# A change to a kernel

A Trainium2 kernel in raw Bass. Each change is traced through the code before it is run; then its result is given, and at the end why.

## The inputs

From the reference program:

~~~python
D_MODEL = 2048
BATCH = 1
SEQ = 256
DEPTH = 1
CHUNK = 64
EPS = 1e-6
SSM_EXPAND = 2
D_INNER = SSM_EXPAND * D_MODEL
SSM_HEAD_DIM = 64
SSM_HEADS = D_INNER // SSM_HEAD_DIM
SSM_GROUPS = 8
SSM_HPG = SSM_HEADS // SSM_GROUPS
SSM_STATE = 128
SSM_CONV = 4
CONV_DIM = D_INNER + 2 * SSM_GROUPS * SSM_STATE
ATTN_HEAD_DIM = 128
ATTN_Q_HEADS = 16
ATTN_KV_HEADS = 4
ATTN_QPK = ATTN_Q_HEADS // ATTN_KV_HEADS
ATTN_SCALE = ATTN_HEAD_DIM ** -0.5
IDX_HEADS = 16
IDX_HEAD_DIM = 64
IDX_SCALE = (IDX_HEAD_DIM ** -0.5) * (IDX_HEADS ** -0.5)
TOPK_MAX = 256
Q_BLOCK = 128
N_BRANCHES = 2
D_FF = 2 * D_MODEL
FFN_CONV = 3
IN_SPLITS = (D_INNER, CONV_DIM, SSM_HEADS,
             ATTN_Q_HEADS * ATTN_HEAD_DIM, ATTN_KV_HEADS * ATTN_HEAD_DIM, ATTN_KV_HEADS * ATTN_HEAD_DIM,
             IDX_HEADS * IDX_HEAD_DIM, IDX_HEAD_DIM, IDX_HEADS,
             N_BRANCHES * D_MODEL)
D_IN_PROJ = sum(IN_SPLITS)
kernel_name = "hybrid_ssd_dsa_gated_sandwich"
def setup_inputs(seed: int = 0) -> dict:
    key = jax.random.key(seed)
    ks = jax.random.split(key, 24)
    f32 = jnp.float32
    nrm = lambda k, shape, fan_in: jax.random.normal(k, shape, f32) * (fan_in ** -0.5)
    gain = lambda k: 1.0 + 0.02 * jax.random.normal(k, (DEPTH, D_MODEL), f32)
    dt0 = jnp.exp(jax.random.uniform(ks[9], (DEPTH, SSM_HEADS), f32) * (math.log(0.1) - math.log(0.001)) + math.log(0.001))
    dt_bias = dt0 + jnp.log(-jnp.expm1(-dt0))
    a_log = jnp.log(jax.random.uniform(ks[10], (DEPTH, SSM_HEADS), f32, 1.0, 16.0))
    return {
        "x": jax.random.normal(ks[0], (BATCH, SEQ, D_MODEL), f32),
        "norm_mix_pre": gain(ks[1]),
        "norm_mix_post": gain(ks[2]),
        "norm_ffn_pre": gain(ks[3]),
        "norm_ffn_post": gain(ks[4]),
        "w_in": nrm(ks[5], (DEPTH, D_MODEL, D_IN_PROJ), D_MODEL),
        "b_gate": 0.01 * jax.random.normal(ks[6], (DEPTH, N_BRANCHES * D_MODEL), f32),
        "conv_xbc_w": nrm(ks[7], (DEPTH, SSM_CONV, CONV_DIM), SSM_CONV),
        "conv_xbc_b": 0.01 * jax.random.normal(ks[8], (DEPTH, CONV_DIM), f32),
        "dt_bias": dt_bias,
        "a_log": a_log,
        "d_skip": 1.0 + 0.02 * jax.random.normal(ks[11], (DEPTH, SSM_HEADS), f32),
        "ssm_norm": 1.0 + 0.02 * jax.random.normal(ks[12], (DEPTH, D_INNER), f32),
        "w_ssm_out": nrm(ks[13], (DEPTH, D_INNER, D_MODEL), D_INNER),
        "w_attn_out": nrm(ks[14], (DEPTH, ATTN_Q_HEADS * ATTN_HEAD_DIM, D_MODEL), ATTN_Q_HEADS * ATTN_HEAD_DIM),
        "w_mix_out": nrm(ks[15], (DEPTH, D_MODEL, D_MODEL), D_MODEL),
        "w_up": nrm(ks[16], (DEPTH, D_MODEL, 2 * D_FF), D_MODEL),
        "conv_ffn_w": nrm(ks[17], (DEPTH, FFN_CONV, 2 * D_FF), FFN_CONV),
        "conv_ffn_b": 0.01 * jax.random.normal(ks[18], (DEPTH, 2 * D_FF), f32),
        "w_down": nrm(ks[19], (DEPTH, D_FF, D_MODEL), D_FF),
    }
def setup_inputs(seed=0):
    import zlib
    import numpy as np
    out = dict(_drawn_inputs(seed))
    spreads = {}
    factors = {'norm_mix_post': 3.354,
     'norm_ffn_pre': 3.55,
     'norm_ffn_post': 4.975,
     'b_gate': 8.0,
     'conv_xbc_b': 5.074,
     'd_skip': 5.215,
     'ssm_norm': 3.513,
     'conv_ffn_b': 7.095}
    for name, (base, spread) in spreads.items():
        noise = np.random.default_rng([zlib.crc32(name.encode()), seed]).standard_normal(out[name].shape)
        drawn = base * np.exp(spread * noise) if base else spread * noise
        out[name] = __import__('jax').numpy.asarray(drawn.astype(out[name].dtype))
    for name, factor in factors.items():
        out[name] = (out[name] * factor).astype(out[name].dtype)
    return out
~~~

## The kernel

This version passes the check below. Parts that the changes do not touch are left out, as marked.

~~~python
from contextlib import ExitStack
import concourse.bass as bass
from concourse import mybir
F32 = mybir.dt.float32
F32R = mybir.dt.float32r
BF16 = mybir.dt.bfloat16
ALU = mybir.AluOpType
ACT = mybir.ActivationFunctionType
AXIS = mybir.AxisListType
P = 128
T = 256
D = 2048
KT = D // P
D_INNER, D_FF = 4096, 4096
GROUPS, HPG, HEAD, STATE = 8, 8, 64, 128
HEADS = GROUPS * HPG
GX = D_INNER // GROUPS // P
QH, KVH = 16, 4
IDXH = 16
TOPK = 64
EPS = 1e-6
ATTN_SCALE = float(P) ** -0.5
IDX_SCALE = (64.0 ** -0.5) * (16.0 ** -0.5)
NONE = -1e30
TAKEN = -3e38
# ... lines 26 to 29 left out
DT0 = C0 + GROUPS * STATE
Q0 = DT0 + HEADS
K0 = Q0 + QH * P
V0 = K0 + KVH * P
QI0 = V0 + KVH * P
KI0 = QI0 + IDXH * 64
GATE0 = KI0 + 64 + IDXH
PAR = {}
# ... lines 38 to 40 left out
    PAR[_name] = _at
    _at += _n
PAR_ROWS = _at
PAR["skip"] = 5 * P
PAR_COLS = 5 * P + 32
HALF, TILE = {}, {}
_h = _t = 0
for _name, _halves, _tiles in (("Q", 136, 34), ("S", 320, 80), ("G", 128, 32), ("O", 192, 32), ("M", 64, 8),
                               ("U", 256, 64), ("D", 128, 8)):
    HALF[_name], TILE[_name] = _h, _t
    _h += _halves
# ... lines 52 to 62 stand in the diff
    def __init__(self, eng, sem):
        self.eng, self.sem, self.n, self.shift, self.per = eng, sem, 0, 0, 0
    def link(self, ins):
        ins.then_inc(self.sem, 1)
        self.n += 1
        return self.n
    def linked(self, mark=None):
        self.eng.wait_ge(self.sem, (self.n if mark is None else mark) + self.shift)
    def enter(self, i, first, per):
        self.start, self.per, self.shift = self.n, per, (i - first) * per
# ... lines 73 to 75 left out
def build(nc, x, norm_mix_pre, norm_mix_post, norm_ffn_pre, norm_ffn_post, w_in, b_gate, conv_xbc_w,
# ... lines 77 to 79 left out
    with ctx:
        def sem(name):
            return ctx.enter_context(nc.semaphore(name))
        ARENA = 207 * 1024 + 512
        base = (nc.sbuf_base + 63) // 64 * 64
        ctx.enter_context(nc.sbuf_tensor("arena", [P, ARENA // 4], F32))
        K = 1024
        def place(name, shape, dt, at):
            size = 2 if dt == BF16 else 4
            for s in shape[1:]:
                size *= s
            at = (at + 31) // 32 * 32
            assert at + size <= ARENA, name
            return nc.alloc_sbuf_tensor_at(name, shape, dt, offset=base + at), at + size
        RH, RY, RO, RG = 0, 32 * K, 96 * K, 128 * K
        RR = 160 * K
        raw, at = place("raw", [P, 4, 4, 256], F32, RR)
        w_hi, at = place("w_hi", [P, 4, 2, 256], F32R, at)
        w_lo, at = place("w_lo", [P, 4, 2, 256], F32R, at)
        tmp, at = place("tmp", [P, 2, T], F32, at)
        par, at = place("par", [P, PAR_COLS], F32, at)
        ident, at = place("ident", [P, P], F32, at)
        ones, at = place("ones", [P, P], F32, at)
        tri, at = place("tri", [P, P], F32, at)
        eps, at = place("eps", [P, 8], F32, at)
        stat, at = place("stat", [P, 3, 16], F32, at)
        mt_b, _ = place("mt_b", [P, 2, 3 * P], F32, at)
        sq, at = place("sq", [P, 2, T], F32, at)
        sq_sum, at = place("sq_sum", [P, T], F32, at)
        rms, at = place("rms", [P, T], F32, at)
        rstd, at = place("rstd", [P, T], F32, at)
        yn, at = place("yn", [P, 2, T], F32, at)
        h_s, _ = place("h_s", [P, KT, 2 * T], F32R, RH)
        y_s, _ = place("y_s", [P, 32, 2 * T], F32R, RY)
        y_raw, _ = place("y_raw", [P, 32, T], F32, RY + 32 * K)
        o_s, _ = place("o_s", [P, KT, 2 * T], F32R, RO)
        q_t, _ = place("q_t", [P, KT, T], F32, RO + 16 * K)
        out_t, _ = place("out_t", [P, 2, D], F32, RO)
# ... lines 118 to 127 stand in the diff
        mix_junk, at = place("mix_junk", [P, WIDE], F32, at)
        diag2, _ = place("diag2", [P, 2, P], F32, at)
        ffn_gain, at = place("ffn_gain", [P, D], F32, RH + 16 * K)
        ffn_junk, _ = place("ffn_junk", [P, WIDE], F32, at)
        k_idx, at = place("k_idx", [P, T], F32, RY + 48 * K)
        dt_w, at = place("dt_w", [P, T], F32, at)
        dtv, at = place("dtv", [64, 9, T], F32, at)
        cs, at = place("cs", [64, T], F32, at)
        assert at <= RY + 64 * K
        small, at = place("small", [64, 4], F32, RY + 20 * K)
        v_t, at = place("v_t", [P, 2, T], F32, at)
        q_idx, at = place("q_idx", [P, 2, 2, T], F32, at)
        rel, at = place("rel", [P, 2, 3 * P], F32, at)
        assert at <= RY + 32 * K
        k_t, at = place("k_t", [P, KVH, T], F32, RG)
        v_tok, at = place("v_tok", [P, KVH, T], F32, at)
        cs_rows, at = place("cs_rows", [P, HPG, 3 * P], F32, at)
        dw_tok, at = place("dw_tok", [P, 2, P], F32, at)
        ncs_tok, at = place("ncs_tok", [P, 2, HEADS], F32, at)
        score, at = place("score", [P, 3 * P], F32, at)
        best, at = place("best", [P, 2, 8], F32, at)
        lg, at = place("lg", [P, 3 * P], F32, at)
        prob, at = place("prob", [P, 3 * P], F32, at)
        prob_t, at = place("prob_t", [P, 3 * P], F32, at)
        stats, at = place("stats", [P, 8], F32, at)
        q_st, at = place("q_st", [P, 2, T], F32, at)
        k_st, at = place("k_st", [P, T], F32, at)
        v_st, at = place("v_st", [P, T], F32, at)
        dt_st, at = place("dt_st", [P, 2, HPG], F32, at)
        ncs_st, at = place("ncs_st", [P, 2, HPG], F32, at)
        assert at <= RG + 32 * K, at - RG
        xc, at = place("xc", [P, GX, T], F32, RY)
        bc, at = place("bc", [P, 2, T], F32, at)
        zs, at = place("zs", [P, GX, T], F32, at)
        yx, at = place("yx", [P, GX, T], F32, at)
        xdt, at = place("xdt", [P, 2, 4 * P], F32, at)
        cb, at = place("cb", [P, 3 * P], F32, at)
        dec, at = place("dec", [P, 2, 3 * P], F32, at)
        mt, at = place("mt", [P, 2, 3 * P], F32, at)
        upad, at = place("upad", [P, 2, T + 4], F32, at)
        cc, at = place("cc", [P, 2, T], F32, at)
        th, at = place("th", [P, 2, T], F32, at)
        assert at <= RY + 32 * K, at - RY
        fpad, at = place("fpad", [P, 2, 2, T + 4], F32, RH)
        fcc, at = place("fcc", [P, 2, T], F32, at)
        fg, at = place("fg", [P, T], F32, at)
        fa, at = place("fa", [P, T], F32, at)
        bank = [ctx.enter_context(nc.psum_tensor(f"bank{b}", [P, 512], F32)) for b in range(8)]
        misc, y_ps = bank[5], bank[6:8]
        raw_in = [sem(f"raw_in{s}") for s in range(4)]
# ... lines 178 to 191 stand in the diff
        tap_first, taps, tanhs, silus = sem("tap_first"), sem("taps"), sem("tanhs"), sem("silus")
        dec_done, mt_done, y_mm, y_out = (sem(n) for n in ("dec_done", "mt_done", "y_mm", "y_out"))
        gated, sq_done, sq_added, rms_done, rstd_done = (sem(n) for n in (
            "gated", "sq_done", "sq_added", "rms_done", "rstd_done"))
        yn_done, yn_hi, y_split, gate_tanh, m_split = (sem(n) for n in (
            "yn_done", "yn_hi", "y_split", "gate_tanh", "m_split"))
        gain_in = [sem("gain_in0"), sem("gain_in1")]
        summed, rooted, inverted, x2_done, x2_sq = (sem(n) for n in ("summed", "rooted", "inverted", "x2_done", "x2_sq"))
        diag2_done, h2_mm, h2_hi, h2_split = (sem(n) for n in ("diag2_done", "h2_mm", "h2_hi", "h2_split"))
        f_first, f_taps, f_gelu, f_act, f_hi, act_split = (sem(n) for n in (
            "f_first", "f_taps", "f_gelu", "f_act", "f_hi", "act_split"))
        out_done, out_sent = sem("out_done"), sem("out_sent")
        act_link, dve_link, pool_link = sem("act_link"), sem("dve_link"), sem("pool_link")
        def col(name, n):
            at = PAR[name] + n
            return par[:, at:at + 1] if isinstance(at, int) else par[:, bass.ds(at, 1)]
        def tile_of(tensor, n):
            if isinstance(n, int):
                return tensor[:, n, :]
            return tensor[:, bass.ds(n, 1), :].rearrange("p a t -> p (a t)")
        def rows_of(a):
            return a.rearrange("a (t p) -> (a t) p" if len(a.shape) == 2 else "a k (t p) -> (a k t) p", p=P)
        out_rows = out.rearrange("a (s p) d -> p (a s) d", p=P)
        x_view = x.rearrange("a (s p) d -> p (a s) d", p=P)
# ... lines 216 to 223 stand in the diff
            wssm = w_ssm_out.rearrange("a (t p) c -> p (a t) c", p=P)
            wattn = w_attn_out.rearrange("a (t p) c -> p (a t) c", p=P)
            wmix = w_mix_out.rearrange("a (t p) c -> p (a t) c", p=P)
            wdown = w_down.rearrange("a (t p) c -> p (a t) c", p=P)
# ... lines 228 to 234 stand in the diff
            def two(w, m, g, u, s):
                slot_free(u)
                for k in range(2):
                    src = w[:, 4 * m:4 * m + 4, k, bass.ds(g, 1), :].rearrange("p t g c -> p t (g c)")
                    sp.dma_start(raw[:, s, :, P * k:P * k + P], src).then_inc(raw_in[s], 16)
            def wide(w, m, c, u, s):
                slot_free(u)
                for k in range(2):
# ... lines 243 to 255 stand in the diff
            with sp.Fori(0, QH // 2) as i:
                for m in range(4):
                    plain(win, m, i * 256 + Q0, i * 4 + (u + m), m)
            u = HALF["S"] // 2
            with sp.Fori(0, GROUPS) as i:
# ... lines 261 to 287 left out
            for n in range(8):
                t, q = n // 4, n % 4
                sp.wait_ge(out_done, n + 1)
                sp.dma_start(out_rows[:, t, WIDE * q:WIDE * q + WIDE],
                             out_t[:, t, WIDE * q:WIDE * q + WIDE]).then_inc(out_sent, 16)
            sp.wait_ge(out_sent, 8 * 16)
        @block.gpsimd
        def _(pool):
            links = Links(pool, pool_link)
            link, linked = links.link, links.linked
# ... lines 298 to 300 left out
            pool.memset(eps[:, 0:1], EPS)
            pool.memset(score[:], 0.0)
            link(pool.memset(dtv[:, 8, :], 1.0))
            linked()
            pool.affine_select(out=ident[:], in_=ident[:], compare_op=ALU.not_equal, fill=1.0, base=0,
# ... lines 306 to 311 stand in the diff
            pool.wait_ge(cs_kept, 16)
            def spread_rows(i, q):
                src = cs_dram[bass.ds(i * HPG + 4 * q, 4), :].partition_broadcast(P)
                pool.dma_start(cs_rows[:, 4 * q:4 * q + 4, 0:T], src).then_inc(rows_in[q], 16)
                pool.dma_start(cs_rows[:, 4 * q:4 * q + 4, T:3 * P], src[:, :, P:T]).then_inc(rows_in[q], 16)
# ... lines 317 to 321 left out
            def stage_ssd(i):
                for s in range(2):
# ... lines 324 to 326 left out
                    last = pool.tensor_copy(ncs_st[:, s, :], at(ncs_tok))
# ... lines 328 to 340 left out
            with pool.Fori(0, GROUPS) as i:
                for n in range(3):
# ... lines 343 to 345 left out
                    pool.tensor_tensor(sq_sum[:], sq[:, 0, :] if n == 0 else sq_sum[:], sq[:, (n + 1) % 2, :],
                                       ALU.add).then_inc(sq_added, 1)
            pool.wait_ge(half_used, HALF["M"])
            for s in range(2):
                pool.dma_start(x_again[:, s, :], x_view[:, s, :]).then_inc(x_again_in, 16)
            pool.dma_start(mix_gain[:], norm_mix_post.rearrange("a d -> (a d)").partition_broadcast(P)).then_inc(gain_in[0], 16)
            pool.wait_ge(half_used, HALF["U"])
            pool.dma_start(ffn_gain[:], norm_ffn_post.rearrange("a d -> (a d)").partition_broadcast(P)).then_inc(gain_in[1], 16)
        @block.scalar
# ... lines 355 to 378 stand in the diff
            def main_copy(i, halves, tiles, h, n, b):
                act.wait_ge(half_used, i * halves + (h + 1))
# ... lines 381 to 419 stand in the diff
                        c = 4 * (p - 4) + j // 2
                        act.wait_ge(misc_ready, 3 + c + 1)
# ... lines 422 to 427 stand in the diff
                for j in range(16):
                    split(i, 16, 72 + j + LEAD)
                    if j % 8 == 7:
# ... lines 431 to 434 left out
            def attention_exp(i, a):
                act.wait_ge(lg_done, i * 2 + (a + 1))
                act.activation(prob[:, 0:P], lg[:, 0:P], ACT.Exp, bias=stats[:, 2:3], accum_out=stats[:, 4:5])
                act.activation(prob[:, P:3 * P], lg[:, P:3 * P], ACT.Exp, bias=stats[:, 3:4],
                               accum_out=stats[:, 5:6]).then_inc(exp_done, 1)
            def attention_pt(i, a):
                act.wait_ge(misc_ready, i * MISC_S + (MISC_Q + (2, 6)[a]))
                act.activation(prob_t[:], misc[:, 0:3 * P], ACT.Copy).then_inc(misc_read, 1)
            def attention_hi(i, a):
                act.wait_ge(misc_ready, i * MISC_S + (MISC_Q + (3, 7)[a]))
                n = i * 2 + a
                dst = o_s[:, n, 0:T] if isinstance(n, int) else o_s[:, bass.ds(n, 1), 0:T].rearrange("p a t -> p (a t)")
# ... lines 447 to 450 left out
                    act.activation(cc[:, t, :], upad[:, t, 3:3 + T], ACT.Identity, scale=col("xbc_w", tile[t] + 3 * 48),
                                   bias=col("xbc_b", tile[t])).then_inc(tap_first, 1)
# ... lines 453 to 556 left out
            def wide_sq(i, per, h, n, k, use, junk):
                act.wait_ge(half_used, i * per + (h + 1))
                for t in range(2):
                    q = i * 4 + (2 * k + t)
                    act.wait_ge(main_out, i * 4 + (n + 2 * k + t))
                    dst = stat[:, use, q:q + 1] if isinstance(q, int) else stat[:, use, bass.ds(q, 1)]
                    act.activation(junk[:], bank[2 * k + t][:], ACT.Square, accum_out=dst).then_inc(main_out, 1)
            def root(use):
                act.wait_ge(summed, use + 1)
                act.activation(stat[:, use, 10:12], stat[:, use, 8:10], ACT.Sqrt, scale=1.0 / D,
                               bias=eps[:, 0:1]).then_inc(rooted, 1)
            def load_root():
                act.activation(eps[:, 4:6], eps[:, 2:4], ACT.Sqrt)
            load_root()
            with act.Fori(0, 2) as i:
                for k in range(2):
                    for j in range(16):
                        split(i, 32, H + 16 * k + j + LEAD)
                    wide_sq(i, 32, H + 16 * k + 15, N, k, 0, mix_junk)
            root(0)
            for n in range(8):
# ... lines 578 to 581 left out
                act.activation(mix_junk[:], x2[:, t, WIDE * q:WIDE * q + WIDE], ACT.Square,
                               accum_out=stat[:, 1, 2 * q + t:2 * q + t + 1]).then_inc(x2_sq, 1)
            root(1)
            def h2_hi_of(kt):
                act.wait_ge(h2_mm, kt + 1)
                act.activation(o_s[:, kt, 0:T], bank[4 + kt % 4][:, 0:T], ACT.Copy,
                               scale=col("ffn_pre", kt)).then_inc(h2_hi, 1)
# ... lines 589 to 637 left out
        def _(dve):
            links = Links(dve, dve_link)
            link, linked = links.link, links.linked
            def lo(i, per, c):
                dve.wait_ge(hi_done, i * per + (c + 1))
                dve.tensor_tensor(w_lo[:, c % 4, :, :], raw[:, (c // 2) % 4, 2 * (c % 2):2 * (c % 2) + 2, :],
                                  w_hi[:, c % 4, :, :].bitcast(F32), ALU.subtract).then_inc(lo_done, 1)
# ... lines 645 to 674 stand in the diff
                what = {
                    2: lambda: dve.tensor_scalar(small[:, 3:4], small[:, 2:3], -1.0, None, ALU.mult),
                    3: lambda: dve.tensor_scalar(v, dt, small[:, 0:1], None, ALU.add),
                    6: lambda: dve.tensor_scalar(w1, e, 1.0, None, ALU.add),
                    8: lambda: dve.tensor_scalar(d, w1, -1.0, None, ALU.add),
                    9: lambda: dve.tensor_scalar(q, d, 1e-30, None, ALU.max),
                    10: lambda: dve.reciprocal(q, q),
# ... lines 682 to 686 left out
                    16: lambda: dve.tensor_scalar(v, dt, small[:, 3:4], None, ALU.mult),
                    17: lambda: dve.tensor_tensor_scan(cs[:], dtv[:, 8, :], v, 0.0, ALU.mult, ALU.add),
                }
                dve.wait_ge(dt_step, step - 1)
                what[step]().then_inc(dt_step, 1)
            def transposed_v(use, tiles):
                dve.wait_ge(misc_ready, use + 1)
# ... lines 694 to 716 stand in the diff
                        if c:
                            dve.wait_ge(scored, c)
                        else:
                            linked()
                        dve.scalar_tensor_tensor(out=score[:, 0:P], in0=rel[:, c % 2, 0:P],
                                                 scalar=dw_tok[:, 0, 64 + c:65 + c], in1=score[:, 0:P],
                                                 op0=ALU.mult, op1=ALU.add)
                        dve.scalar_tensor_tensor(out=score[:, P:3 * P], in0=rel[:, c % 2, P:3 * P],
                                                 scalar=dw_tok[:, 1, 64 + c:65 + c], in1=score[:, P:3 * P],
                                                 op0=ALU.mult, op1=ALU.add).then_inc(scored, 1)
                    if p == 8 and j == 0:
# ... lines 728 to 735 stand in the diff
            with dve.Fori(0, 4) as i:
                links.enter(i, 0, 8)
                for j in range(16):
                    if j % 8 == 4:
                        linked()
                    lo(i, 16, 72 + j + LEAD)
# ... lines 742 to 779 left out
            def conv_taps(i, k, tile):
                mark = [0, 0]
                for n in (2, 1, 0):
                    for t in range(2):
# ... lines 784 to 787 left out
                        ins = dve.scalar_tensor_tensor(out=cc[:, t, :], in0=upad[:, t, n:n + T],
                                                       scalar=col("xbc_w", tile[t] + n * 48), in1=cc[:, t, :],
# ... lines 790 to 899 left out
                        scaled((j + 1) % 2, tile_of(y_raw, i * 4 + (j - 9)), col("ssm_norm", i * 4 + (j - 9)))
# ... lines 901 to 991 left out
                dve.scalar_tensor_tensor(out=o_s[:, kt, T:2 * T], in0=bank[4 + kt % 4][:, 0:T], scalar=col("ffn_pre", kt),
                                         in1=o_s[:, kt, 0:T].bitcast(F32), op0=ALU.mult, op1=ALU.subtract).then_inc(h2_split, 1)
            link(dve.memset(fpad[:, :, :, 0:2], 0.0))
            H, N = HALF["U"], TILE["U"]
            def ffn_conv(f, k):
                mark = [0, 0]
                for n in (1, 0):
                    for t in range(2):
# ... lines 1000 to 1003 left out
                        ins = dve.scalar_tensor_tensor(out=fcc[:, t, :], in0=fpad[:, k, t, n:n + T],
# ... lines 1005 to 1063 left out
        def _(pe):
            def half(i, per, c, src, k0, b0, b1, start):
                pe.wait_ge(lo_done, i * per + (c + 1))
                for k in range(2):
                    for t, b in enumerate((b0, b1)):
# ... lines 1069 to 1071 left out
                        last = pe.matmul(bank[b][:, T:2 * T], w_lo[:, w[0], w[1], w[2]], src[:, k0 + k, 0:T],
                                         start=False, stop=True, skip_group_check=True)
                last.then_inc(half_used, 1)
            def wide_half(i, per, c, src, kt, b):
                pe.wait_ge(lo_done, i * per + (c + 1))
                hi = w_hi[:, c % 4, :, :].rearrange("p k c -> p (k c)")
                low = w_lo[:, c % 4, :, :].rearrange("p k c -> p (k c)")
                for t in range(2):
                    for w, at in ((hi, 0), (low, 0), (hi, T)):
                        last = pe.matmul(bank[b + t][:], src[:, kt, at + P * t:at + P * t + P], w,
                                         start=kt == 0 and w is hi and at == 0, stop=True, skip_group_check=True)
# ... lines 1083 to 1112 stand in the diff
                for j in range(8):
                    if p == 0:
# ... lines 1115 to 1131 stand in the diff
                        for s in range(2):
                            last = pe.transpose(misc[:, T + 64 * s:T + 64 * s + 64], cs[:, P * s:P * s + P],
                                                ident[0:64, 0:64])
                        last.then_inc(misc_ready, 1)
                    if 4 <= p < 8 and j % 2 == 0:
                        c = 4 * (p - 4) + j // 2
                        t, r = c % 4 // 2, 64 * (c % 2)
                        pe.wait_ge(misc_read, 3 + c)
                        pe.wait_ge(tile_out, 2 * p)
# ... lines 1141 to 1146 stand in the diff
                    for j in range(8):
                        half(i, 16, 72 + 8 * k + j, h_s, 2 * j, 2 * k, 2 * k + 1, j == 0)
            H, N = HALF["S"], TILE["S"]
            def misc_free(i, use):
                pe.wait_ge(misc_read, i * MISC_S + (MISC_Q + use))
            def logits(i, a):
# ... lines 1153 to 1156 left out
                mm(misc[:, P:3 * P], q_st[:, a, P:T], k_st[:], False).then_inc(misc_ready, 1)
            def probs_t(i, a):
                misc_free(i, (1, 5)[a])
                pe.wait_ge(prob_done, i * 2 + (a + 1))
                for n in range(3):
                    last = pe.transpose(misc[:, P * n:P * n + P], prob[:, P * n:P * n + P], ident[:])
# ... lines 1163 to 1279 left out
def kernel(**inputs):
# ... lines 1281 to 1285 left out
    for name in _INS:
        a = np.ascontiguousarray(inputs[name])
        arrays[f"in_{name}"] = a
        args.append(nc.dram_tensor(f"in_{name}", a.shape, mybir.dt.from_np(a.dtype), kind="ExternalInput").ap())
    args.append(nc.dram_tensor("out", (1, T, D), F32, kind="ExternalOutput").ap())
# ... lines 1291 to 1293 left out
~~~

## The check

Each version is built for the chip and then run in the instruction-level simulator with its race detector on. The run must end, and the outputs must be finite and agree with the reference within bounds. A version can fail by a data race, a semaphore race, a deadlock, NaN or inf, wrong values, a read of memory that it has not written, or a refusal by the build. The simulator fills memory that was never written with NaN and refuses most reads of bytes that still belong to an earlier tile.

## Change 1, to the kernel above

~~~diff
--- before.py
+++ after.py
@@ -52,11 +52,13 @@
     _t += _tiles
 HALVES = _h
 LEAD = 3
-FIRST_LOADS, LOADS = 1, 2
+LOADS, EXTRA_LOADS = 2, 2
 MISC_Q = 3 + IDXH
 MISC_S = 9
 MISC_G = MISC_Q + GROUPS * MISC_S
 PAR_LOADS = 12
+X_CHUNK = 512
+H_TURNS = [()] + [(2 * j + 4, 2 * j + 5) for j in range(1, 6)] + [(), ()]
 WIDE = 512
 H2_TURNS = [range(6)] + [(2 * j + 4, 2 * j + 5) for j in range(1, 6)] + [(), ()]
 class Links:
@@ -118,10 +120,10 @@
         gate, _ = place("gate", [P, 32, T], F32, RG)
         gained, _ = place("gained", [P, 2, D], F32, RG)
         x2, _ = place("x2", [P, 2, D], F32, RG + 16 * K)
-        h_t, at = place("h_t", [P, KT, T], F32, RY)
+        junk, at = place("junk", [P, 2, 2 * WIDE], F32, RY)
+        mix_rows, at = place("mix_rows", [KT, P], F32, at)
         par_rows, at = place("par_rows", [P, 6, P], F32, at)
         skip2, at = place("skip2", [32, 2], F32, at)
-        diag, _ = place("diag", [P, 2, P], F32, RY + 30 * K)
         x_rows, at = place("x_rows", [P, 2, D], F32, RY + 32 * K)
         x_again, at = place("x_again", [P, 2, D], F32, RY)
         mix_gain, at = place("mix_gain", [P, D], F32, at)
@@ -178,14 +180,16 @@
         hi_done, lo_done, half_used = sem("hi_done"), sem("lo_done"), sem("half_used")
         main_out, tile_out = sem("main_out"), sem("tile_out")
         misc_ready, misc_read = sem("misc_ready"), sem("misc_read")
-        x_in = [sem("x_in0"), sem("x_in1")]
+        x_in = [[sem(f"x_in{s}{n}") for n in range(2)] for s in range(2)]
+        mix_in, mix_mm, mix_out = sem("mix_in"), sem("mix_mm"), sem("mix_out")
         par_in, small_in, skip_in, cs_kept, x_again_in = (sem(n) for n in (
             "par_in", "small_in", "skip_in", "cs_kept", "x_again_in"))
         rows_in, rows_masked = [sem("rows_in0"), sem("rows_in1")], sem("rows_masked")
         consts, skip_rows, par_mm, par_out, par_half = (sem(n) for n in (
             "consts", "skip_rows", "par_mm", "par_out", "par_half"))
-        x_sq, x_rms, x_norm, xt_mm, h_out, h_split = (sem(n) for n in (
-            "x_sq", "x_rms", "x_norm", "xt_mm", "h_out", "h_split"))
+        x_sq, x_sums, x_rms, x_inv, xn_act, xn_dve, xn_pool = (sem(n) for n in (
+            "x_sq", "x_sums", "x_rms", "x_inv", "xn_act", "xn_dve", "xn_pool"))
+        h_mm, h_hi, h_split = sem("h_mm"), sem("h_hi"), sem("h_split")
         dt_step, scored, mask_set = sem("dt_step"), sem("scored"), sem("mask_set")
         staged_attn, staged_ssd = sem("staged_attn"), sem("staged_ssd")
         lg_done, exp_done, prob_done, o_hi = sem("lg_done"), sem("exp_done"), sem("prob_done"), sem("o_hi")
@@ -216,8 +220,10 @@
         block = ctx.enter_context(nc.Block())
         @block.sync
         def _(sp):
-            for s in range(2):
-                sp.dma_start(x_rows[:, s, :], x_view[:, s, :]).then_inc(x_in[s], 16)
+            for n in range(2):
+                for s in range(2):
+                    at = slice(2 * WIDE * n, 2 * WIDE * n + 2 * WIDE)
+                    sp.dma_start(x_rows[:, s, at], x_view[:, s, at]).then_inc(x_in[s][n], 16)
             win = w_in.rearrange("a (t p) c -> p (a t) c", p=P)
             win_bc = w_in[:, :, B0:DT0].rearrange("a (t p) (w g c) -> p (a t) w g c", p=P, w=2, c=STATE)
             wup = w_up.rearrange("a (t p) (w f c) -> p (a t) w f c", p=P, w=2, c=P)
@@ -228,7 +234,8 @@
             def slot_free(u):
                 sp.wait_ge(lo_done, 2 * u - 6)
             def plain(w, m, c, u, s):
-                slot_free(u)
+                if not isinstance(u, int) or u >= 4:
+                    slot_free(u)
                 for k in (1, 0):
                     sp.dma_start(raw[:, s, 2 * k:2 * k + 2, :],
                                  w[:, 4 * m + 2 * k:4 * m + 2 * k + 2, bass.ds(c, 256)]).then_inc(raw_in[s], 16)
@@ -243,13 +250,15 @@
                     sp.dma_start(raw[:, s, 2 * k:2 * k + 2, :].rearrange("p a c -> p (a c)"),
                                  w[:, 2 * m + k:2 * m + k + 1, bass.ds(c, WIDE)].rearrange("p a c -> p (a c)")).then_inc(
                                      raw_in[s], 16)
-            for s in range(2):
-                sp.wait_ge(x_in[s], 16)
-            for n, c in enumerate((KI0, KI0, DT0, KI0 + 64)):
-                sp.dma_start(raw[:, :, :, 64 * n:64 * n + 64].rearrange("p s t c -> p (s t) c"),
-                             win[:, :, c:c + 64]).then_inc(raw_in[n], 16)
-            u = 4
-            for c in ([V0, V0 + 256] + [QI0 + 256 * p for p in range(4)] + [K0, K0 + 256]):
+            for m in range(4):
+                plain(win, m, V0, m, m)
+            for m in range(4):
+                slot_free(4 + m)
+                for n, c in enumerate((KI0, KI0, DT0, KI0 + 64)):
+                    sp.dma_start(raw[:, m, :, 64 * n:64 * n + 64],
+                                 win[:, 4 * m:4 * m + 4, c:c + 64]).then_inc(raw_in[m], 16)
+            u = 8
+            for c in ([V0 + 256] + [QI0 + 256 * p for p in range(4)] + [K0, K0 + 256]):
                 for m in range(4):
                     plain(win, m, c, u + m, m)
                 u += 4
@@ -306,6 +315,24 @@
                                pattern=[[-1, P]], channel_multiplier=1)
             pool.affine_select(out=tri[:], in_=tri[:], compare_op=ALU.is_ge, fill=NONE, base=0,
                                pattern=[[1, P]], channel_multiplier=-1).then_inc(consts, 1)
+            pool.wait_ge(x_inv, 1)
+            for s in range(2):
+                pool.tensor_scalar(x_rows[:, s, 3 * X_CHUNK:D], x_rows[:, s, 3 * X_CHUNK:D], stat[:, 0, 10 + s:11 + s], None,
+                                   ALU.mult).then_inc(xn_pool, 1)
+            rows = {"mix_pre": norm_mix_pre, "ffn_pre": norm_ffn_pre, "gate_b": b_gate, "xbc_b": conv_xbc_b,
+                    "ssm_norm": ssm_norm, "ffn_b": conv_ffn_b, "xbc_w": conv_xbc_w, "ffn_w": conv_ffn_w}
+            loads = 0
+            pool.dma_start(small[:, 0:1], dt_bias.rearrange("a h -> h a")).then_inc(small_in, 16)
+            pool.dma_start(small[:, 1:2], a_log.rearrange("a h -> h a")).then_inc(small_in, 16)
+            pool.dma_start(skip2[:], d_skip.rearrange("a (t w) -> (a t) w", w=2)).then_inc(skip_in, 16)
+            for name, a in rows.items():
+                src = rows_of(a)
+                r0, n = PAR[name], src.shape[0]
+                for b in range(r0 // P, (r0 + n - 1) // P + 1):
+                    lo, hi = max(r0, b * P), min(r0 + n, b * P + P)
+                    pool.dma_start(par_rows[lo - b * P:hi - b * P, b, :], src[lo - r0:hi - r0, :]).then_inc(par_in, 16)
+                    loads += 1
+            assert loads == PAR_LOADS, loads
             cs_dram = nc.dram_tensor("cs_dram", (HEADS, T), F32, kind="Internal").ap()
             pool.wait_ge(dt_step, 17)
             pool.dma_start(cs_dram, cs[:]).then_inc(cs_kept, 16)
@@ -355,24 +382,11 @@
         def _(act):
             links = Links(act, act_link)
             link, linked = links.link, links.linked
-            rows = {"mix_pre": norm_mix_pre, "ffn_pre": norm_ffn_pre, "gate_b": b_gate, "xbc_b": conv_xbc_b,
-                    "ssm_norm": ssm_norm, "ffn_b": conv_ffn_b, "xbc_w": conv_xbc_w, "ffn_w": conv_ffn_w}
-            loads = 0
-            for name, a in rows.items():
-                src = rows_of(a)
-                r0, n = PAR[name], src.shape[0]
-                for b in range(r0 // P, (r0 + n - 1) // P + 1):
-                    lo, hi = max(r0, b * P), min(r0 + n, b * P + P)
-                    act.dma_start(par_rows[lo - b * P:hi - b * P, b, :], src[lo - r0:hi - r0, :]).then_inc(par_in, 16)
-                    loads += 1
-            assert loads == PAR_LOADS, loads
-            act.dma_start(skip2[:], d_skip.rearrange("a (t w) -> (a t) w", w=2)).then_inc(skip_in, 16)
-            act.dma_start(small[:, 0:1], dt_bias.rearrange("a h -> h a")).then_inc(small_in, 16)
-            act.dma_start(small[:, 1:2], a_log.rearrange("a h -> h a")).then_inc(small_in, 16)
+            act.dma_start(mix_rows[:], rows_of(norm_mix_pre)).then_inc(mix_in, 16)
             def split(i, per, c):
                 slot, m = (c // 2) % 4, c % 2
                 if m == 0:
-                    act.wait_ge(raw_in[slot], i * (LOADS * 2 * per) + 16 * (LOADS * (c // 8 + 1) + FIRST_LOADS - LOADS))
+                    act.wait_ge(raw_in[slot], i * (LOADS * 2 * per) + 16 * (LOADS * (c // 8 + 1) + (EXTRA_LOADS if c >= 8 else 0)))
                 if not isinstance(i, int) or i * per + c >= 4:
                     act.wait_ge(half_used, i * per + (c - 3))
                 act.activation(w_hi[:, c % 4, :, :], raw[:, slot, 2 * m:2 * m + 2, :], ACT.Copy).then_inc(hi_done, 1)
@@ -381,39 +395,52 @@
                 if not isinstance(i, int) or i * tiles + n >= 2:
                     act.wait_ge(tile_out, i * tiles + (n - 1))
                 act.activation(tmp[:, n % 2, :], bank[b][:, 0:T], ACT.Copy).then_inc(main_out, 1)
-            for s in range(2):
-                act.wait_ge(x_in[s], 16)
-                act.activation(h_t[:, 8 * s:8 * s + 8, :].rearrange("p a t -> p (a t)"), x_rows[:, s, :],
-                               ACT.Square, accum_out=eps[:, 2 + s:3 + s]).then_inc(x_sq, 1)
-            act.wait_ge(x_sq, 2)
+            def x_scaled(q):
+                at = slice(X_CHUNK * q, X_CHUNK * q + X_CHUNK)
+                act.activation(x_rows[:, 0, at], x_rows[:, 0, at], ACT.Copy,
+                               scale=stat[:, 0, 10:11]).then_inc(xn_act, 1)
+            def h_hi_of(kt):
+                act.wait_ge(h_mm, kt + 1)
+                act.activation(h_s[:, kt, 0:T], bank[4 + kt % 4][:, 0:T], ACT.Copy,
+                               scale=col("mix_pre", kt)).then_inc(h_hi, 1)
             act.wait_ge(consts, 1)
-            act.activation(eps[:, 4:6], eps[:, 2:4], ACT.Sqrt, scale=1.0 / D, bias=eps[:, 0:1]).then_inc(x_rms, 1)
-            act.wait_ge(par_mm, 1)
-            act.activation(par[:, 0:512], bank[6][:], ACT.Copy).then_inc(par_out, 1)
-            act.wait_ge(par_mm, 2)
-            act.activation(par[:, 512:PAR_ROWS], bank[7][:, 0:PAR_ROWS - 512], ACT.Copy).then_inc(par_out, 1)
-            act.activation(par[:, 5 * P:PAR_COLS], bank[7][:, P:P + 32], ACT.Copy).then_inc(par_out, 1)
-            act.wait_ge(par_out, 3)
-            for slot in range(4):
-                act.wait_ge(raw_in[slot], 16)
-            for h in range(LEAD):
-                split(0, 0, h)
-            for kt in range(KT):
-                act.wait_ge(xt_mm, kt // 2 + 1)
-                act.activation(h_t[:, kt, :], bank[kt // 2][:, kt % 2 * T:kt % 2 * T + T], ACT.Copy,
-                               scale=col("mix_pre", kt)).then_inc(h_out, 1)
-            act.wait_ge(small_in, 32)
-            act.activation(small[:, 2:3], small[:, 1:2], ACT.Exp).then_inc(dt_step, 1)
+            act.activation(stat[:, 2, 0:1], eps[:, 0:1], ACT.Sqrt)
+            for n in range(2):
+                act.wait_ge(x_in[0][n], 16)
+                act.activation(junk[:, 0, :], x_rows[:, 0, 2 * WIDE * n:2 * WIDE * n + 2 * WIDE], ACT.Square,
+                               accum_out=stat[:, 0, 2 * n:2 * n + 1]).then_inc(x_sq, 1)
+                if n == 0:
+                    act.wait_ge(mix_mm, 1)
+                    act.activation(par[:, 0:KT], bank[0][:, 0:KT], ACT.Copy).then_inc(mix_out, 1)
+                    act.wait_ge(x_sq, 1)
+            act.wait_ge(x_sums, 1)
+            act.activation(stat[:, 0, 8:10], stat[:, 0, 6:8], ACT.Sqrt, scale=1.0 / D, bias=eps[:, 0:1]).then_inc(x_rms, 1)
+            split(0, 0, 0)
+            act.wait_ge(x_inv, 1)
+            x_scaled(0)
+            act.wait_ge(mix_out, 1)
+            for kts, q, h in (((0, 1), 1, 1), ((2, 3), 2, 2), ((4, 5), None, None)):
+                for kt in kts:
+                    h_hi_of(kt)
+                if q is not None:
+                    x_scaled(q)
+                    split(0, 0, h)
             for p in range(9):
                 for j in range(8):
                     h = 8 * p + j
+                    if p == 0:
+                        for kt in H_TURNS[j]:
+                            h_hi_of(kt)
                     split(0, 0, h + LEAD)
-                    if p == 1 and j == 1:
+                    if p == 2 and j == 0:
+                        act.wait_ge(small_in, 32)
+                        act.activation(small[:, 2:3], small[:, 1:2], ACT.Exp).then_inc(dt_step, 1)
+                    if p == 2 and j == 1:
                         act.wait_ge(dt_step, 3)
                         act.activation(dtv[:, 1, :], dtv[:, 0, :], ACT.Abs).then_inc(dt_step, 1)
                         act.wait_ge(dt_step, 4)
                         act.activation(dtv[:, 2, :], dtv[:, 1, :], ACT.Exp, scale=-1.0).then_inc(dt_step, 1)
-                    if p == 1 and j == 3:
+                    if p == 2 and j == 3:
                         act.wait_ge(dt_step, 6)
                         act.activation(dtv[:, 4, :], dtv[:, 3, :], ACT.Ln).then_inc(dt_step, 1)
                     if 4 <= p < 8 and j % 2 == 1:
@@ -422,6 +449,11 @@
                         if c >= 2:
                             act.wait_ge(scored, c - 1)
                         act.activation(rel[:, c % 2, :], misc[:, 0:3 * P], ACT.Relu).then_inc(misc_read, 1)
+                    if p == 8 and j == 2:
+                        act.wait_ge(par_mm, 1)
+                        act.activation(par[:, KT:4 * P], bank[6][:, KT:4 * P], ACT.Copy)
+                        act.activation(par[:, 4 * P:PAR_ROWS], bank[7][:, 0:PAR_ROWS - 4 * P], ACT.Copy)
+                        act.activation(par[:, 5 * P:PAR_COLS], bank[7][:, P:P + 32], ACT.Copy).then_inc(par_out, 1)
                 for t in range(2):
                     main_copy(0, 0, 0, 8 * p + 7, 2 * p + t, 2 * ((p + 1) % 2) + t)
             with act.Fori(0, 4) as i:
@@ -645,30 +677,37 @@
             def evac(i, per, n, b, dst):
                 dve.wait_ge(main_out, i * per + (n + 1))
                 dve.tensor_tensor(dst, bank[b][:, T:2 * T], tmp[:, n % 2, :], ALU.add).then_inc(tile_out, 1)
-            dve.wait_ge(consts, 1)
+            def x_scaled(q):
+                at = slice(X_CHUNK * q, X_CHUNK * q + X_CHUNK)
+                dve.tensor_scalar(x_rows[:, 1, at], x_rows[:, 1, at], stat[:, 0, 11:12], None,
+                                  ALU.mult).then_inc(xn_dve, 1)
+            def h_lo_of(kt):
+                dve.wait_ge(h_hi, kt + 1)
+                dve.scalar_tensor_tensor(out=h_s[:, kt, T:2 * T], in0=bank[4 + kt % 4][:, 0:T], scalar=col("mix_pre", kt),
+                                         in1=h_s[:, kt, 0:T].bitcast(F32), op0=ALU.mult, op1=ALU.subtract).then_inc(h_split, 1)
+            for n in range(2):
+                at = slice(2 * WIDE * n, 2 * WIDE * n + 2 * WIDE)
+                dve.wait_ge(x_in[1][n], 16)
+                if n:
+                    linked()
+                link(dve.tensor_tensor_reduce(out=junk[:, 1, :], in0=x_rows[:, 1, at], in1=x_rows[:, 1, at], scale=1.0,
+                                              scalar=0.0, op0=ALU.mult, op1=ALU.add,
+                                              accum_out=stat[:, 0, 2 * n + 1:2 * n + 2]))
+            linked()
+            dve.wait_ge(x_sq, 2)
+            dve.tensor_tensor(stat[:, 0, 6:8], stat[:, 0, 0:2], stat[:, 0, 2:4], ALU.add).then_inc(x_sums, 1)
             dve.wait_ge(x_rms, 1)
-            link(dve.reciprocal(eps[:, 6:8], eps[:, 4:6]))
-            linked()
-            for s in range(2):
-                dve.tensor_scalar(diag[:, s, :], ident[:], eps[:, 6 + s:7 + s], None, ALU.mult).then_inc(x_norm, 1)
-            dve.wait_ge(skip_in, 16)
-            dve.tensor_copy(par_rows[0:32, 5, :].rearrange("p (w c) -> p w c", w=2),
-                            skip2[:].rearrange("p (w a) -> p w a", a=1).to_broadcast([32, 2, HEAD])).then_inc(skip_rows, 1)
-            dve.wait_ge(par_out, 3)
-            for name, n in (("xbc_w", 192), ("xbc_b", 48), ("gate_b", 32)):
-                a = par[:, PAR[name]:PAR[name] + n]
-                dve.tensor_scalar(a, a, 0.5, None, ALU.mult).then_inc(par_half, 1)
-            for h in range(LEAD):
-                lo(0, 0, h)
-            marks = []
-            for kt in range(KT + 1):
-                if kt < KT:
-                    dve.wait_ge(h_out, kt + 1)
-                    marks.append(link(dve.tensor_copy(h_s[:, kt, 0:T], h_t[:, kt, :])))
-                if kt:
-                    linked(marks[kt - 1])
-                    dve.tensor_tensor(h_s[:, kt - 1, T:2 * T], h_t[:, kt - 1, :], h_s[:, kt - 1, 0:T].bitcast(F32),
-                                      ALU.subtract).then_inc(h_split, 1)
+            dve.reciprocal(stat[:, 0, 10:12], stat[:, 0, 8:10]).then_inc(x_inv, 1)
+            dve.wait_ge(x_inv, 1)
+            x_scaled(0)
+            dve.wait_ge(mix_out, 1)
+            for kts, q, h in (((), None, 0), ((0, 1), 1, 1), ((2, 3), 2, 2), ((4, 5), None, None)):
+                for kt in kts:
+                    h_lo_of(kt)
+                if q is not None:
+                    x_scaled(q)
+                if h is not None:
+                    lo(0, 0, h)
             def dt_chain(step):
                 v, e, w1, ln, d, q, z = (dtv[:, n, :] for n in (0, 2, 3, 4, 5, 6, 7))
                 dt = dt_w[0:64, :]
@@ -694,23 +733,26 @@
                 dve.tensor_copy(v_tok[:, tiles:tiles + 2, :].rearrange("p a t -> p (a t)"), misc[:]).then_inc(misc_read, 1)
             for p in range(9):
                 for j in range(8):
+                    if p == 0:
+                        for kt in H_TURNS[j]:
+                            h_lo_of(kt)
                     lo(0, 0, 8 * p + j + LEAD)
-                    if p == 1:
+                    if p == 2:
                         for step in ((2, 3), (), (6,), (8, 9), (10, 11), (12, 13), (14, 15), (16,))[j]:
                             dt_chain(step)
-                    if p == 2 and j == 0:
+                    if p == 3 and j == 0:
                         dt_chain(17)
                     if p == 2 and j == 4:
                         transposed_v(0, 0)
-                    if p == 2 and j == 7:
-                        dve.wait_ge(misc_ready, 2)
+                    if p == 3 and j == 7:
+                        dve.wait_ge(misc_ready, 3)
                         link(dve.tensor_copy(dw_tok[:], misc[:, 0:T].rearrange("p (s c) -> p s c", s=2)))
                         dve.tensor_scalar(ncs_tok[:], misc[:, T:T + P].rearrange("p (s c) -> p s c", s=2), -1.0, None,
                                           ALU.mult).then_inc(misc_read, 1)
                         linked()
                         link(dve.tensor_scalar(dw_tok[:, :, 64:80], dw_tok[:, :, 64:80], IDX_SCALE, None, ALU.mult))
                     if p == 3 and j == 4:
-                        transposed_v(2, 2)
+                        transposed_v(1, 2)
                     if 4 <= p < 8 and j % 2 == 1:
                         c = 4 * (p - 4) + j // 2
                         dve.wait_ge(misc_read, 3 + c + 1)
@@ -728,8 +770,16 @@
                         dve.wait_ge(scored, IDXH)
                         dve.memset(score[0:64, 64:P], NONE)
                         link(dve.memset(score[0:64, P + 192:3 * P], NONE))
-                for t in range(2):
-                    dst = ([k_idx[:], dt_w[:]][t] if p == 0 else v_t[:, t, :] if p < 3 else
+                        dve.wait_ge(skip_in, 16)
+                        dve.tensor_copy(par_rows[0:32, 5, :].rearrange("p (w c) -> p w c", w=2),
+                                        skip2[:].rearrange("p (w a) -> p w a", a=1).to_broadcast([32, 2, HEAD])).then_inc(skip_rows, 1)
+                    if p == 8 and j == 4:
+                        dve.wait_ge(par_out, 1)
+                        for name, n in (("xbc_w", 192), ("xbc_b", 48), ("gate_b", 32)):
+                            a = par[:, PAR[name]:PAR[name] + n]
+                            dve.tensor_scalar(a, a, 0.5, None, ALU.mult).then_inc(par_half, 1)
+                for t in range(2):
+                    dst = ([k_idx[:], dt_w[:]][t] if p == 1 else v_t[:, t, :] if p < 3 else
                            q_idx[:, p % 2, t, :] if p < 7 else k_t[:, 2 * (p - 7) + t, :])
                     evac(0, 0, 2 * p + t, 2 * ((p + 1) % 2) + t, dst)
             linked()
@@ -1083,30 +1133,23 @@
                 last.then_inc(half_used, 1)
             def mm(o, a, b, start=True):
                 return pe.matmul(o, a, b, start=start, stop=True, skip_group_check=True)
-            def h_bank(b):
-                for k in range(2):
-                    for s in range(2):
-                        kt = 2 * b + k
-                        last = mm(bank[b][:, T * k + P * s:T * k + P * s + P], x_rows[:, s, P * kt:P * kt + P],
-                                  diag[:, s, :])
-                last.then_inc(xt_mm, 1)
+            def h_bank(kt):
+                if kt >= 4:
+                    pe.wait_ge(h_split, kt - 3)
+                if kt % 4 == 0:
+                    if kt < 12:
+                        pe.wait_ge(xn_act, kt // 4 + 1)
+                        pe.wait_ge(xn_dve, kt // 4 + 1)
+                    else:
+                        pe.wait_ge(xn_pool, 2)
+                for s in range(2):
+                    last = pe.transpose(bank[4 + kt % 4][:, P * s:P * s + P], x_rows[:, s, P * kt:P * kt + P], ident[:])
+                last.then_inc(h_mm, 1)
             pe.wait_ge(consts, 1)
-            pe.wait_ge(par_in, 16 * PAR_LOADS)
-            for b in range(4):
-                last = pe.transpose(bank[6][:, P * b:P * b + P], par_rows[:, b, :], ident[:])
-            last.then_inc(par_mm, 1)
-            rest = PAR_ROWS - 4 * P
-            pe.transpose(bank[7][:, 0:rest], par_rows[0:rest, 4, :], ident[0:rest, 0:rest])
-            pe.wait_ge(x_norm, 2)
-            for b in range(2):
-                h_bank(b)
-            pe.wait_ge(skip_rows, 1)
-            pe.transpose(bank[7][:, P:P + 32], par_rows[0:32, 5, :], ident[0:32, 0:32]).then_inc(par_mm, 1)
-            for b in range(2, 8):
-                if b == 6:
-                    pe.wait_ge(par_out, 3)
-                h_bank(b)
-            pe.wait_ge(h_out, KT)
+            pe.wait_ge(mix_in, 16)
+            pe.transpose(bank[0][:, 0:KT], mix_rows[:], ident[0:KT, 0:KT]).then_inc(mix_mm, 1)
+            for kt in range(4):
+                h_bank(kt)
             for p in range(9):
                 if p >= 2:
                     pe.wait_ge(tile_out, 2 * p - 2)
@@ -1115,17 +1158,20 @@
                         pe.wait_ge(h_split, 2 * j + 2)
                     b = 2 * ((p + 1) % 2)
                     half(0, 0, 8 * p + j, h_s, 2 * j, b, b + 1, j == 0)
+                    if p == 0 and j < 6:
+                        for kt in (2 * j + 4, 2 * j + 5):
+                            h_bank(kt)
                     if (p, j) in ((2, 2), (3, 2)):
                         pe.wait_ge(tile_out, 2 * p)
                         if p == 3:
-                            pe.wait_ge(misc_read, 2)
+                            pe.wait_ge(misc_read, 1)
                         for t in range(2):
                             for s in range(2):
                                 last = pe.transpose(misc[:, T * t + P * s:T * t + P * s + P],
                                                     v_t[:, t, P * s:P * s + P], ident[:])
                         last.then_inc(misc_ready, 1)
-                    if (p, j) == (2, 6):
-                        pe.wait_ge(misc_read, 1)
+                    if (p, j) == (3, 6):
+                        pe.wait_ge(misc_read, 2)
                         pe.wait_ge(dt_step, 17)
                         for s in range(2):
                             pe.transpose(misc[:, P * s:P * s + P], dt_w[:, P * s:P * s + P], ident[:])
@@ -1141,6 +1187,14 @@
                         q = q_idx[r:r + 64, (p - 1) % 2, t, :]
                         mm(misc[:, 0:P], q[:, 0:P], k_idx[r:r + 64, 0:P])
                         mm(misc[:, P:3 * P], q[:, P:T], k_idx[r:r + 64, :], False).then_inc(misc_ready, 1)
+                    if (p, j) == (8, 1):
+                        pe.wait_ge(par_in, 16 * PAR_LOADS)
+                        pe.wait_ge(skip_rows, 1)
+                        for b in range(4):
+                            pe.transpose(bank[6][:, P * b:P * b + P], par_rows[:, b, :], ident[:])
+                        rest = PAR_ROWS - 4 * P
+                        pe.transpose(bank[7][:, 0:rest], par_rows[0:rest, 4, :], ident[0:rest, 0:rest])
+                        pe.transpose(bank[7][:, P:P + 32], par_rows[0:32, 5, :], ident[0:32, 0:32]).then_inc(par_mm, 1)
             with pe.Fori(0, 4) as i:
                 for k in range(2):
                     pe.wait_ge(tile_out, i * 4 + (18 + 2 * k - 2))
~~~

### Trace

1. The hunks, in order.
- Constants: `LOADS, EXTRA_LOADS = 2, 2`, `X_CHUNK`, `H_TURNS`.
- Layout: `h_t` and `diag` go; `junk` and `mix_rows` come before `par_rows` and `skip2` at `RY`.
- Semaphores: `x_in[s][n]`, `mix_*`, `x_sums`, `x_inv`, `xn_*`, `h_mm`, `h_hi`.
- SP: four x loads; V0 weights first, then the mixed KI/DT chunk.
- Pool: scales columns 1536..2047 of `x_rows`, then takes over the parameter loads.
- ACT: sums of squares move from `eps[:, 2:4]` to `stat`; `h_hi_of` is new; dt steps move to p=2; the parameter copies move to p=8.
- DVE: half the squares, `h_lo_of`, shifted dt and transpose turns.
- PE: `h_bank` uses banks 4..7 by `transpose`; parameter transposes move to (8,1).

2. Layout, from `RY`. `junk` is 2·1024·4 = 8192 bytes, `mix_rows` ends at 8704, `par_rows` at 11776, `skip2` at 11784. `small` starts at 20480 and `x_rows` at 32768, ending at 49152, where `k_idx` begins. Nothing live in p=0..8 overlaps these.

3. Raw loads. Does `split` count them right? Slots 0..3 get two DMAs for V0 (32), four for the mixed chunk (96), then two each. `split` waits 16·2 = 32 for c=0..7, 16·(4+2) = 96 for c=8..15, 16·(6+2) = 128 for c=16. At c=72 it asks 16·22 = 352, and the slot has had 2+4+8·2 = 22 DMAs from nine passes. The mixed DMAs follow `slot_free(4 + m)`, lo_done 2m+2, which comes after the first unit's splits, so no early increments can meet the 32. The full 16 per DMA is awaited each time.

4. Norm statistics. ACT writes `stat[:, 0, 0]` and `[2]`, DVE `[1]` and `[3]`; the add gives `[6:8]`, Sqrt `[8:10]`, reciprocal `[10:12]`. DVE has `linked()` and `x_sq` 2 before the add. ACT's two writes to `junk[:, 0, :]` are separated by `act.wait_ge(x_sq, 1)`. DVE lost its direct wait on `consts`; ACT's wait reaches it through `x_rms`.

5. Scaling in place. Each scaler starts after `x_inv` 1, hence after all squares. PE takes kt 0..3 after `xn_act` and `xn_dve` 1, kt 4..7 after 2, kt 8..11 after 3, kt 12..15 after `xn_pool` 2, one increment for each s. Every column chunk is covered.

6. Do the h turns deadlock? PE fills banks 4..7 with kt 0..3. ACT and DVE drain kt 0,1, scale chunk 1 and handle w 1, then drain kt 2,3, scale chunk 2 and handle w 2. Half 0 needs `h_split` 2 and `lo_done` 1, which are both there; then `h_bank(4)` needs `h_split` 1 and `xn` 2. ACT turn j=1 wants kt 6,7, issued after half 1. A middle trip: half 3 needs `h_split` 8, given by turn 1. Half 5 needs 12, given by turn 3, and then kt 14,15 are issued for turn 5. Half 7 needs 16. `split` c=4 needs `half_used` 1. No cycle appears.

7. PSUM banks. DVE reads a bank after `h_hi` of the same kt, and PE rewrites it after `h_split` kt-3, so the three engines stay apart. Bank 0's gain column is read by ACT before `mix_out`; PE reaches bank 0 again at p=1, behind `h_split` values that DVE gives only after `mix_out`. `misc` (bank 5) first serves v at (2,2), after all 16 splits.

8. Reordered tiles. V0 goes into `v_t` at p=0; (2,2) waits `tile_out` 4. The p=2 overwrite needs `half_used` 24, after those transposes. At (3,2) `tile_out` 6 and `misc_read` 1 hold; `transposed_v(1, 2)` waits `misc_ready` 2. (3,6) waits `misc_read` 2 and dt step 17, gives ready 3, and DVE gives read 3, as the score code expects at c=0.

9. dt chain. `dt_w` is evacuated at the end of p=1. Step 1 is ACT at (2,0) after `small_in` 32; step 3 on DVE waits for step 2's completion, a later DVE instruction. ACT (2,1) waits 3, (2,3) waits 6, and step 17 is at (3,0). This closes without a cycle.

10. Parameters at p=8. DVE increments `skip_rows` at j=0, PE transposes at (8,1), ACT copies at j=2 after `par_mm` 1, DVE halves at j=4 after `par_out` 1. `split` at (8,2) is c=69 and needs `half_used` 66, which half 65 gives before the transposes. Columns 0..15 are kept from the early copy, and 16 onward are written here.

11. Removed writes: who still reads them? The old ACT code had `accum_out=eps[:, 2 + s:3 + s]`, the only printed writer of `eps[:, 2:4]`. The new code puts the sums in `stat`. Yet the unchanged code before the mix-out loop keeps `act.activation(eps[:, 4:6], eps[:, 2:4], ACT.Sqrt)` in `load_root()`, called once the heads are done.

12. Does another line fill those bytes? Pool writes only `eps[:, 0:1]` in `pool.memset(eps[:, 0:1], EPS)`. The other changed uses of `eps` are reads of column 0. `eps` is placed by an advancing `at`, and the overlay `mt_b` starts after `stat`, so no alias is seen over `eps`. Lines 298 to 300 of the pool block are left out; the separate memset of one column speaks against a full fill there. The new table warm-up reads `eps[:, 0:1]` and writes `stat[:, 2, 0:1]`, which does not touch columns 2 and 3.

13. Effect. `load_root` reads two columns per partition that nothing in the new version writes. The result in `eps[:, 4:6]` has no printed reader, so output values need not suffer, but the instruction itself reads unwritten memory holding NaN.

14. Weighing. The handshakes traced close, and the stale operand of `load_root` is met on every schedule. A read of never-written memory is the expected first failure; a report of NaN on the way from the same instruction is the nearest alternative.

Verdict before the run: it reads memory that it has not written, or goes out of bounds (chance of passing: 6 in 100).

### Result

The version read memory that it had not written, or went out of bounds.

~~~text
RuntimeError: Attempt to read data for sbuf tensor eps_57 (id: 15) accessed memory that's uninitialized
~~~

## Trying a fix

Steps 11 to 13 found this fault: the message's `eps_57` is the tile `eps`, and `load_root` reads its columns 2 to 3, which lost their writer. The dummy Sqrt needs a written operand; column 0, set to `EPS` before `consts`, supplies one without restoring the old sums.

~~~diff
--- before.py
+++ after.py
@@ -599,5 +599,5 @@
                                bias=eps[:, 0:1]).then_inc(rooted, 1)
             def load_root():
-                act.activation(eps[:, 4:6], eps[:, 2:4], ACT.Sqrt)
+                act.activation(eps[:, 4:5], eps[:, 0:1], ACT.Sqrt)
             load_root()
             with act.Fori(0, 2) as i:
~~~

Column 0 is written by the Pool engine and ordered before every ACT use by the wait on `consts`, so the read is defined. Column 4 has no printed reader, and no semaphore count or space total moves. The remaining risk is a second fault after `load_root`, such as a left-out reader of the old columns, or a race reported late. The reused `stat` columns look ordered by the `x_inv`, `xn_*` and `h_mm` chain, so a pass is likely. Chance of passing: 87 in 100.

The patched version passed the check.

The pass confirms that the read of the two unwritten columns was the fault and that no second one hid behind it; the patched version was not run on a chip. By the check's rule it cures the fault: the operand is now written and already ordered by `consts`, so no wait is added and no part of the change is given up. Some lines are left out, so that no line there uses the result in column 4 rests on the matching outputs. Column 5 has lost its printed writer, and a read of it unwritten would have failed the run.

## Why change 1 failed

The deciding rule is the check's own: memory that an activation such as this Sqrt reads must be written before it is read, even when nobody uses the result. In the passing kernel the two `accum_out` writes of the sums of squares protected `load_root`.

On a chip the Sqrt would work on leftover bytes, but no printed line reads its result, and its name suggests that it only brings in the Sqrt table. So there only the checker would object; this was not run.

The trace in hindsight. Steps 11 and 12 decided it: they listed the readers of the removed `accum_out` columns and looked for another writer. Step 3 is false where it says "2+4+8·2 = 22 DMAs from nine passes". Nine passes give a slot 2+4+7·2 = 20; the load for c=72 itself, the first after them, brings 22, so the wait for 352 still matches. Step 12 rested partly on the left-out lines 298 to 300, judging from the one-column memset that they hold no full fill of `eps`. The message settles that doubt, and also step 14's alternative of a NaN report. The patched version's pass bears out steps 13 and 14: the other handshakes held.

To carry over. When a change removes or moves a write, search the whole kernel for what still reads the old bytes, including instructions whose result nobody uses. Each such read needs another write before it, or another operand, or has to go.
